# A change to a kernel

A Trainium2 kernel in raw Bass. Each change is traced through the code before it is run; then its result is given, and at the end why.

## The inputs

From the reference program:

~~~python
D_MODEL = 2048
BATCH = 1
SEQ = 256
DEPTH = 1
GRID_W = 64
CTX_LEN = 256
N_MIXERS = 3
N_MOD = 6
MLP_HIDDEN = 4 * D_MODEL
NORM_EPS = 1e-6
FNET_GROUPS = 8
FNET_GROUP_DIM = D_MODEL // FNET_GROUPS
HGRN_EXPAND = 128
HGRN_HEADS = D_MODEL // HGRN_EXPAND
HGRN_DK = HGRN_EXPAND
HGRN_DV = D_MODEL // HGRN_HEADS
HGRN_F = HGRN_HEADS * HGRN_DK
HGRN_CHUNK = 16
DIFF_HEAD_DIM = 128
DIFF_HEADS = D_MODEL // (2 * DIFF_HEAD_DIM)
DIFF_V_DIM = 2 * DIFF_HEAD_DIM
Q_BLOCK = 128
ROPE_BASE = 10000.0
F32 = jnp.float32
HEAD_DIM = 128
D_MIX = D_MODEL
GLA_HEADS = D_MIX // 2 // HEAD_DIM
GLA_DK = HEAD_DIM // 2
GLA_DV = HEAD_DIM
GLA_RANK = 16
GLA_TAU = 16.0
GLA_CHUNK = 64
FOX_HEADS = D_MIX // 4 // HEAD_DIM
FOX_BLOCK = 128
MEM_HEADS = 4
MEM_TOKENS = 256
N_OUT_HEADS = GLA_HEADS + FOX_HEADS + MEM_HEADS
D_FF = 4 * D_MODEL
EPS = 1e-6
_drawn_inputs = setup_inputs
def setup_inputs(seed=0):
    out = dict(first_inputs(seed))
    for name, value in second_inputs(seed + 1).items():
        if name != "x":
            out[name + "_2"] = value
    return out
def setup_inputs(seed=0):
    import zlib
    import numpy as np
    out = dict(_drawn_inputs(seed))
    spreads = {}
    factors = {'b_mod': 3.461,
     'attn_norm_g_2': 3.87,
     'fox_q_norm_g_2': 8.0,
     'fox_k_norm_g_2': 8.0,
     'mem_norm_g_2': 8.0,
     'mem_q_norm_g_2': 8.0,
     'mem_k_norm_g_2': 8.0,
     'out_norm_g_2': 6.7,
     'mlp_norm_g_2': 12.086}
    for name, (base, spread) in spreads.items():
        noise = np.random.default_rng([zlib.crc32(name.encode()), seed]).standard_normal(out[name].shape)
        drawn = base * np.exp(spread * noise) if base else spread * noise
        out[name] = __import__('jax').numpy.asarray(drawn.astype(out[name].dtype))
    for name, factor in factors.items():
        out[name] = (out[name] * factor).astype(out[name].dtype)
    return out
~~~

## The kernel

This version passes the check below. Parts that the changes do not touch are left out, as marked.

~~~python
from contextlib import ExitStack
import concourse.bass as bass
import numpy as np
from concourse import mybir
F32 = mybir.dt.float32
F32R = mybir.dt.float32r
U8 = mybir.dt.uint8
ALU = mybir.AluOpType
ACT = mybir.ActivationFunctionType
AX = mybir.AxisListType
P = 128
D = 2048
S = 256
HALVES = S // P
KT = D // P
FF = 4 * D
GC = 512
CH = 8
RAW = 8
FIRST = 12
QT = FF // D
# ... lines 22 to 27 stand in the diff
G1_QUADS = tuple(n for n in range(32) if n // QUAD not in (1, 7))
SH1_QUADS = tuple(n for n in range(32) if n // QUAD in (2, 6))
SH2_QUADS = tuple(n for n in range(32) if n // QUAD in (1, 2, 4, 5))
# ... lines 31 to 39 left out
VROW = dict(c=0, ng0=16, ng2=32, attn=48, mem=64, mlp=80, out=96, gab=112, fqg=116, fkg=117, mqg=118, mkg=119)
VROWS = 120
def program(nc, x, c, w_mod, b_mod, norm_g, w_mlp_in, w_mlp_out, fnet_w_out, mem, attn_g, w_in, gla_w2, gla_b,
# ... lines 43 to 45 left out
    with ctx:
        sems = {}
        def sem(name):
            if name not in sems:
                sems[name] = ctx.enter_context(nc.semaphore(name))
            return sems[name]
        BASE = 16512
        KB = 1024
        O_WH, O_RAW = 0, 32 * KB
        O_H, O_XT, O_U, O_Y = 80 * KB, 96 * KB, 128 * KB, 160 * KB
# ... lines 56 to 58 left out
        def at(name, shape, dt, offset):
            return nc.alloc_sbuf_tensor_at(name, shape, dt, offset=BASE + offset)
        def const(name, shape, dt, size=4):
            n = int(np.prod(shape[1:])) * size
            t = at(name, shape, dt, const_at[0])
            const_at[0] += (n + 31) // 32 * 32
            assert const_at[0] <= 207 * KB + 800
            return t
        raw = at("raw", [P, FIRST, MODC], F32, O_RAW)
        raw_y = at("raw_y", [P, 4, MODC], F32, O_Y)
        raw_u = at("raw_u", [P, 2, MODC], F32, O_U + 24 * KB)
        wh = at("wh", [P, CH, 2, GC], F32R, O_WH)
        wl = at("wl", [P, FIRST, 2, GC], F32R, O_RAW)
        wl_u = at("wl_u", [P, 2, 2, GC], F32R, O_U + 24 * KB)
        h = at("h", [P, HALVES, D], F32, O_H)
        xt = at("xt", [P, KT, 2, S], F32R, O_XT)
        u = at("u", [P, KT, 2, S], F32R, O_U)
        y = at("y", [P, HALVES, D], F32, O_Y)
        acc = [at(f"acc{i}", [P, D], F32, o) for i, o in enumerate((O_ACC0, O_ACC1))]
        tmp = at("tmp", [P, 4, S], F32, O_TMP)
        slot = at("slot", [P, MODC], F32, O_SLOT)
        xn = at("xn", [P, 2, HALVES, D], F32R, O_U)
        junk = at("junk", [P, D], F32, O_U)
        acc2 = at("acc2", [P, D], F32, O_U + 16 * KB)
        x1t = at("x1t", [P, KT, S], F32, O_U)
# ... lines 84 to 90 stand in the diff
        rbc = at("rbc", [P, S], F32, O_SLOT + 2 * KB)
        zt = at("zt", [P, HALVES, GC], F32, O_RAW + RAW * 4 * KB)
        tok = at("tok", [P, HALVES, GC], F32, O_TMP)
        dfth = at("dfth", [P, 2, 2 * S], F32R, O_TMP)
        dftl = at("dftl", [P, 2, 2 * S], F32R, O_SLOT)
        AU = O_U
        qg, kg, bg, eg, qd, kd, soff = (at(n, [P, 4, S], F32, AU + i * 4 * KB)
                                        for i, n in enumerate(("qg", "kg", "bg", "eg", "qd", "kd", "soff")))
        gat, ffz, fft, fc = (at(n, [64, S], F32, AU + (28 + i) * KB) for i, n in enumerate(("gat", "ffz", "fft", "fc")))
        wsh = at("wsh", [P, KT, 64], F32R, AU + 16 * KB)
        wsl = at("wsl", [P, KT, 64], F32R, AU + 20 * KB)
        pf = at("pf", [P, 8, S], F32, AU + 16 * KB)
        pm = at("pm", [P, 8, S], F32, AU + 24 * KB)
        fq, fk, fv, mq = (at(n, [P, 4, S], F32, O_H + i * 4 * KB) for i, n in enumerate(("fq", "fk", "fv", "mq")))
        pt = at("pt", [P, 4, 2, S], F32, O_H)
        ot = at("ot", [P, 4, HALVES, GC], F32, O_Y)
        sd = at("sd", [P, 16, P], F32, O_Y + 8 * KB)
# ... lines 108 to 110 left out
        w2 = at("w2", [16, GC], F32, O_ACC1 + 4 * KB)
        mk = at("mk", [P, 4, S], F32, O_ACC1)
        mv = at("mv", [P, HALVES, GC], F32, O_ACC1 + 4 * KB)
        mask = at("mask", [P, HALVES, S], F32, O_SLOT)
        fcq = at("fcq", [P, 8], F32, O_SLOT + 3 * KB)
        head_sq = [at(f"head_sq{i}", [P, 8, P], F32, O_RAW + RAW * 4 * KB + i * 8 * KB) for i in range(2)]
        fcb = at("fcb", [P, 4, S], F32, O_RAW + RAW * 4 * KB + 4 * KB)
        bias = at("bias", [P, 8, S], F32, O_RAW + RAW * 4 * KB + 8 * KB)
        ident = const("ident", [P, P], F32)
        ones = const("ones", [P, P], F32)
        vrow = const("vrow", [P, P], F32)
        vt = const("vt", [P, VROWS], F32)
        lmask = const("lmask", [P, 8, P], U8, 1)
# ... lines 124 to 135 stand in the diff
        mk_dram = nc.dram_tensor("mk_spill", [P, 4 * S], F32).ap()
        mv_dram = nc.dram_tensor("mv_spill", [P, HALVES * GC], F32).ap()
        fc_dram = nc.dram_tensor("fc_spill", [4, S], F32).ap()
        h_dram = nc.dram_tensor("h_spill", [P, HALVES * D], F32).ap()
        def rows(w):
            return w.rearrange("(kt p) n -> p kt n", p=P)
        def flat(ap):
            return ap.rearrange("p a b -> p (a b)")
        def v(name, n=1, i=0):
            return vt[:, VROW[name] + i:VROW[name] + i + n]
# ... lines 146 to 150 left out
        C_ML1 = C_SH2 + MODN + HEAD
        G_MEM, G_FN, G_ML1 = 0, 2, 2 + GQ
# ... lines 153 to 158 stand in the diff
                ("chunk", 2), ("tile", 22), ("tile", 23), ("chunk", 3), ("tile", 24), ("chunk", 4), ("tile", 25), ("tile", 26),
                ("chunk", 5), ("tile", 27), ("chunk", 6), ("tile", 28), ("tile", 29), ("tile", 30), ("tile", 31), ("chunk", 7)]
# ... lines 161 to 210 left out
        def row_loads(engine, part):
            vec_rows = [("c", c[0], KT), ("ng0", norm_g[0, 0], KT), ("ng2", norm_g[0, 2], KT), ("attn", attn_g, KT),
# ... lines 213 to 217 left out
            for dst, src in rows_of[part::2]:
                engine.dma_start(dst, src).then_inc(sem(f"rows_in{part}"), 16)
        block = ctx.enter_context(nc.Block())
        @block.sync
        def _(sp):
            def load(cc, view):
                s, use = slot_of(cc)
                before = USES[s][use - 2] if use > 1 else None
                if before in CHUNK_AT:
                    sp.wait_ge(sem("chunk_used"), CHUNK_AT[before] + 1)
# ... lines 228 to 234 stand in the diff
            def raw_slot(s, view):
                return tile_at(s) if len(view.shape) == 2 else tile_at(s).rearrange("p (t n) -> p t n", t=2)
            def mod_view(vec, n):
                kt, half = mod_part(n)
                return w_mod[0, kt * P:(kt + 1) * P, vec * D + half * MODC:vec * D + (half + 1) * MODC]
            def weight(w, i, col):
                return rows(w)[:, 2 * i:2 * i + 2, col:col + GC]
            sp.dma_start(y[:, :, :], mem[0].rearrange("(a p) d -> p a d", p=P)).then_inc(sem("mem_in"), 16)
            row_loads(sp, 1)
            sp.dma_start(h[:, :, :], x[0].rearrange("(a p) d -> p a d", p=P)).then_inc(sem("x_in"), 16)
# ... lines 245 to 272 left out
            def ring_group(m0, view_of, part=range(CH)):
                for i in part:
                    sp.wait_ge(sem("chunk_used"), m0 + (i - RAW + 1))
# ... lines 276 to 301 left out
            def store(g, half=slice(0, HALVES)):
                cols = slice(g * GC, (g + 1) * GC)
                sp.dma_start(out[0].rearrange("(a p) d -> p a d", p=P)[:, half, cols], h[:, half, cols]).then_inc(sem("stored"), 16)
            for g in range(GQ - 1):
                sp.wait_ge(sem("evacuated"), G_ML2 + 2 * QT * GQ - GQ + g + 1)
                store(g)
            sp.wait_ge(sem("half_out"), 2)
            store(GQ - 1, slice(0, 1))
            sp.wait_ge(sem("evacuated"), G_ML2 + 2 * QT * GQ)
            store(GQ - 1, slice(1, HALVES))
            sp.wait_ge(sem("stored"), 16 * (GQ + 1))
        @block.gpsimd
        def _(pool):
            pool.memset(ones[:, :], 1.0).then_inc(sem("const_set"), 1)
            pool.memset(eps[:, :], EPS).then_inc(sem("const_set"), 1)
            def seed(n, a, vec):
# ... lines 318 to 320 left out
                pool.dma_start(t[0:1, :], b_mod[0:1, vec * D:(vec + 1) * D]).then_inc(sem(f"acc{a}_seeded"), 16)
# ... lines 322 to 330 left out
            pool.dma_start(mk_dram, flat(mkt[:, :, :])).then_inc(sem("mk_spilled"), 16)
            pool.wait_ge(sem("evacuated"), 2)
# ... lines 333 to 339 stand in the diff
            seed(5, 2, 3)
            pool.wait_ge(sem("evacuated"), G_ML1)
            seed(6, 0, 5)
            with pool.Fori(0, QT * GQ) as n2:
                for half in range(2):
# ... lines 345 to 348 left out
                    pool.dma_start(slot[:, :], rows(w_mod[0])[:, bass.ds(n2, 1), 5 * D + half * MODC:5 * D + (half + 1) * MODC]
# ... lines 350 to 364 left out
            pool.dma_start(h_dram, flat(h[:, :, :])).then_inc(sem("h_spilled"), 16)
# ... lines 366 to 370 left out
            pool.dma_start(flat(mk[:, :, :]), mk_dram).then_inc(sem("mkv_in"), 16)
            pool.dma_start(flat(mv[:, :, :]), mv_dram).then_inc(sem("mkv_in"), 16)
# ... lines 373 to 381 left out
            pool.dma_start(flat(h[:, :, :]), h_dram).then_inc(sem("h_back"), 16)
        @block.tensor
        def _(pe):
            mm = nc.tensor.matmul
            def T_chunk(G, i, wide, s, split, beside=None, bank=None, at=None):
# ... lines 387 to 389 left out
                def high(t, j):
                    kt = 2 * i + t
                    mm(ps[:, 4 * par + j, :], wh[:, at, t, j * P:(j + 1) * P], flat(xt[:, kt, :, :]), start=kt == 0, stop=kt == KT - 1,
                       skip_group_check=True)
# ... lines 394 to 433 left out
            def transposes(build, src, rounds=range(4), drained=None):
                for half in range(HALVES):
                    pe.wait_ge(sem("dg_ready"), 2 * build + half + 1)
                for r in rounds:
                    if build == 0 and r:
                        pe.wait_ge(sem("xt_ready"), r)
                    elif r >= 2:
                        if drained is None:
# ... lines 442 to 452 left out
            for part in range(2):
                pe.wait_ge(sem(f"rows_in{part}"), 16 * ((N_ROWS + 1 - part) // 2))
# ... lines 455 to 474 left out
            def mod_sum(a, bank, halves=(0, 1), kts=None, end=True):
                for kt in kts or range(8 * halves[0], 8 * halves[-1] + 8):
                    last = mm(ps[:, bank, kt:kt + 1], (acc[0], acc[1], acc2)[a][:, kt * P:(kt + 1) * P], ones[:, 0:1], start=True, stop=True,
                              skip_group_check=True)
                if end:
                    last.then_inc(sem("mod_mm"), 1)
            def keep_busy(n, bank):
                for _ in range(n):
                    mm(ps[:, bank, 0:P], ident[:, :], ident[:, :], start=True, stop=True)
            def tok_bank(g):
                return 4 if g == 7 else 4 + 2 * (g % 2)
            def dft_tokens(g, beside=None):
                if g >= 2:
# ... lines 488 to 498 stand in the diff
                                beside(n)
                last.then_inc(sem("dft_t"), 1)
# ... lines 501 to 535 left out
            for i in range(CH):
# ... lines 537 to 544 left out
                N_chunk(G_MEM + 1, i, xt, False, *early(CH + i), beside={
                    1: sum_pair(0, 7, range(4)), 2: sum_pair(0, 7, range(4, 8)), 5: sum_pair(1, 1, range(4))}.get(i))
                sh1_rows(CH + i)
                if i == 3:
                    pe.wait_ge(sem("mksq_ready"), 1)
                    pe.wait_ge(sem("tok_out"), 7)
# ... lines 551 to 570 stand in the diff
            pe.wait_ge(sem("mk_ln"), 1)
# ... lines 572 to 581 stand in the diff
            pe.wait_ge(sem("rows_folded"), 5)
            def gate_rows(k, banks, a=0):
                for n, b in enumerate(banks):
                    last = mm(ps[:, b, :], ones[:, :], acc[a][:, n * GC:(n + 1) * GC], start=True, stop=True)
                last.then_inc(sem("gate_mm"), 1)
# ... lines 587 to 596 stand in the diff
            pe.wait_ge(sem("slot_used"), 2)
            for n in (KT - 1, MODN - 1):
                pe.wait_ge(*mod_used(mod_c(C_FN, n)))
# ... lines 600 to 885 left out
        def _(act):
# ... lines 887 to 894 left out
            def hi(i, landed, used):
# ... lines 896 to 898 left out
                A(flat(wh[:, i, :, :]), tile_at(landed[0]), ACT.Copy).then_inc(sem("w_hi"), 1)
# ... lines 900 to 908 left out
            def root(n):
                act.wait_ge(sem("ssm_ready"), n)
                A(srt[:, :], ssm[:, :], ACT.Sqrt, bias=eps[:, 0:1], scale=1.0 / D).then_inc(sem("rooted"), 1)
# ... lines 912 to 920 left out
            A(vtmp[:, :], v("c", KT), ACT.Exp, scale=-1.0).then_inc(sem("c_exp"), 1)
# ... lines 922 to 935 left out
            A(xn[:, 0, 0, :], h[:, 0, :], ACT.Copy, scale=rstd[:, 0:1]).then_inc(sem("xn_hi"), 1)
            act.wait_ge(sem("consts_in"), 16 * N_CONSTS)
            A(dfth[:, :, :], dft_raw[:, :, :], ACT.Copy).then_inc(sem("dft_hi"), 1)
            A(xn[:, 0, 1, :], h[:, 1, :], ACT.Copy, scale=rstd[:, 1:2]).then_inc(sem("xn_hi"), 1)
            xt_hi(0, v("mem", KT), (1,))
            def tok_out(g):
# ... lines 942 to 948 stand in the diff
                    hi_static(0)
                    hi_static(1)
# ... lines 951 to 958 left out
            A(flat(mksq[:, :, :]).rearrange("p (b n) -> p b n", b=2), ps[:, 0:2, :], ACT.Square).then_inc(sem("mksq_ready"), 1)
            A(flat(mkt[:, :, :]).rearrange("p (b n) -> p b n", b=2), ps[:, 0:2, :], ACT.Copy).then_inc(sem("evacuated"), 1)
            for m in range(CH + 4, 2 * CH):
                hi_static(m)
                if m == 2 * CH - 3:
                    act.wait_ge(sem("mk_mm"), 1)
                    A(flat(mksq[:, :, :]).rearrange("p (b n) -> p b n", b=2), ps[:, 4:6, :], ACT.Ln, bias=eps[:, 0:1],
                      scale=1.0 / P).then_inc(sem("mk_ln"), 1)
                    act.wait_ge(sem("mk_ln"), 1)
                    A(mksq[:, :, :], mksq[:, :, :], ACT.Exp, scale=-0.5).then_inc(sem("mk_root"), 1)
            act.wait_ge(sem("chunk_used"), 2 * CH)
# ... lines 970 to 1001 stand in the diff
            A(tmp[:, 0, 0:1], eps[:, 0:1], ACT.Sqrt)
            for g in range(GQ):
# ... lines 1004 to 1013 left out
            def h_squares(n0, ns=range(4), piece=1):
                for n in ns:
                    a, b = divmod(n, 2)
                    act.wait_ge(sem("h_piece"), n0 + piece * (n + 1))
                    A(flat(tmp[:, :, :]), h[:, a, b * 1024:(b + 1) * 1024], ACT.Square,
# ... lines 1019 to 1023 left out
            for r in range(4):
                act.wait_ge(sem("turned"), 4 + r + 1)
                for j in range(4):
                    kt = 4 * r + j
                    last = A(x1t[:, kt, :], ps[:, 4 + 2 * (r % 2) + j // 2, (j % 2) * S:(j % 2 + 1) * S], ACT.Copy,
                             scale=a2[:, kt:kt + 1])
# ... lines 1030 to 1043 left out
            def out_hi(g):
                def step(j):
                    if j == 1:
                        act.wait_ge(sem("turned"), 12 + g + 1)
                        for n in range(4):
                            kt = 4 * g + n
                            last = A(xt[:, kt, 0, :], ps[:, 6 + n // 2, (n % 2) * S:(n % 2 + 1) * S], ACT.Copy,
                                     scale=v("mlp", 1, kt))
                        last.then_inc(sem("xt_hi"), 1)
                return step
            def mlp_quarter(G0, ups, q, first=None, last=False):
                def up(p, e, between=None):
# ... lines 1056 to 1058 left out
                    A(tmp[:, :, :], ps[:, b0:b0 + 4, S:2 * S], ACT.Copy).then_inc(sem("up_lo"), 1)
                    act.wait_ge(sem("up_sq"), q * 4 + p * 2 + (ups + e + 1))
                    A(u[:, bass.ds(p * 8 + 4 * e, 4), 0, :], tmp[:, :, :], ACT.Copy).then_inc(sem("u_hi"), 1)
                def first_pair():
# ... lines 1063 to 1071 left out
                    A(tmp[:, :, :], ps[:, 0:4, S:2 * S], ACT.Copy).then_inc(sem("up_lo"), 1)
                    act.wait_ge(sem("up_sq"), 1)
                    A(u[:, 0:4, 0, :], tmp[:, :, :], ACT.Copy).then_inc(sem("u_hi"), 1)
# ... lines 1075 to 1078 left out
                    A(flat(tmp[:, :, :]).rearrange("p (b n) -> p b n", b=2), ps[:, 6:8, :], ACT.Copy).then_inc(sem("up_lo"), 1)
                    act.wait_ge(sem("evacuated"), G0 + 2)
                    A(u[:, 4:8, 0, :], tmp[:, :, :], ACT.Copy).then_inc(sem("u_hi"), 1)
# ... lines 1082 to 1116 left out
            def last_squares(a):
# ... lines 1118 to 1121 left out
                A(flat(tmp[:, 0:2, :]), y[:, a, D - GC:], ACT.Square, accum_out=ssq[:, a, 3:4]).then_inc(sem("ysq"), 1)
            def raw_hi(r, js=range(4)):
                act.wait_ge(sem("turned"), 8 + r + 1)
                for j in js:
                    kt = 4 * r + j
                    last = A(xt[:, kt, 0, :], ps[:, RAW_TURN[r] + j // 2, (j % 2) * S:(j % 2 + 1) * S], ACT.Copy,
                             scale=v("attn", 1, kt))
# ... lines 1129 to 1150 left out
            A(wsh[:, :, :], wsr[:, :, :], ACT.Copy).then_inc(sem("ws_hi"), 1)
            def lvl_exp(n):
                act.wait_ge(sem("lvl_d"), n + 1)
                A(eg[:, :, :], eg[:, :, :], ACT.Exp, scale=1.0 / GLA_TAU).then_inc(sem("lvl_e"), 1)
            def head_factor(name, ready, value, bank, scale_of):
# ... lines 1156 to 1168 left out
                A(factor[name][:, :], factor[name][:, :], ACT.Ln, bias=eps[:, 0:1], scale=1.0 / P).then_inc(sem("head_ln"), 1)
                act.wait_ge(sem("head_ln"), n)
                A(factor[name][:, :], factor[name][:, :], ACT.Exp, scale=-0.5).then_inc(sem("head_root"), 1)
# ... lines 1172 to 1176 left out
            def head_in(name, dst, bank, gain):
                act.wait_ge(sem("tok_turn"), HEAD_INS.index(name) + 1)
                A(flat(dst[:, :, :]).rearrange("p (b n) -> p b n", b=2), ps[:, bank:bank + 2, :], ACT.Copy,
                  scale=v(gain)).then_inc(sem("head_in"), 1)
            def gate_hi(n):
                act.wait_ge(sem("gate_turn"), n + 1)
                for j in range(4):
                    last = A(u[:, 4 * n + j, 0, :], ps[:, GATE_BANK[n] + j // 2, (j % 2) * S:(j % 2 + 1) * S], ACT.Copy,
                             scale=v("out", 1, 4 * n + j))
# ... lines 1186 to 1199 left out
            def gate_exp(k):
# ... lines 1201 to 1203 left out
                A(gt[:, :, :], gt[:, :, :], ACT.Exp, scale=-1.0).then_inc(sem("gate_e"), 1)
# ... lines 1205 to 1267 left out
        def _(dve):
            V = nc.vector
            steps = [0]
            def link(ins):
                steps[0] += 1
                ins.then_inc(sem("dve_step"), 1)
                dve.wait_ge(sem("dve_step"), steps[0])
            def lo(i, s, hi_value):
                dve.wait_ge(sem("w_hi"), hi_value)
                V.tensor_tensor(flat(low_at(s)), tile_at(s), flat(wh[:, i, :, :]).bitcast(F32),
                                ALU.subtract).then_inc(sem("w_lo"), 1)
# ... lines 1279 to 1286 left out
            def gemv(vec, c0, n, a):
# ... lines 1288 to 1296 left out
                V.scalar_tensor_tensor(out=t, in0=tile_at(s), scalar=siluc[:, kt:kt + 1], in1=t,
                                       op0=ALU.mult, op1=ALU.add).then_inc(mod_used(mod_c(c0, n))[0], 1)
            folds = [0]
            def fold(vec, c0, half, a, bank):
# ... lines 1301 to 1304 left out
                V.scalar_tensor_tensor(out=t, in0=ps[:, bank:bank + 2, :], scalar=1.0 / QP, in1=t,
                                       op0=ALU.mult, op1=ALU.add).then_inc(sem("rows_folded"), 1)
                folds[0] += 1
                summed[vec, half] = (sem("rows_folded"), folds[0])
            def mean(parts, n, done, value, half=slice(0, HALVES), meanwhile=None):
                dve.wait_ge(sem(done), value)
                V.tensor_reduce(ssm[:, half], ssq[:, half, 0:parts], AX.X, ALU.add).then_inc(sem("ssm_ready"), 1)
# ... lines 1312 to 1338 left out
            V.tensor_tensor(siluc[:, :], v("c", KT), vtmp[:, :], ALU.mult).then_inc(sem("silu_ready"), 1)
            dve.wait_ge(sem("silu_ready"), 1)
            V.tensor_copy(silu32[:, :, :], siluc[:, :].rearrange("p (k o) -> p k o", o=1).to_broadcast([P, KT, QP])).then_inc(sem("silu_ready"), 1)
# ... lines 1342 to 1345 left out
            def normed_lo(a):
                dve.wait_ge(sem("xn_hi"), a + 1)
                V.scalar_tensor_tensor(out=xn[:, 1, a, :], in0=h[:, a, :], scalar=rstd[:, a:a + 1],
                                       in1=xn[:, 0, a, :].bitcast(F32), op0=ALU.mult,
                                       op1=ALU.subtract).then_inc(sem("xn_lo"), 1)
            for n in range(MODN):
                if n == 6:
# ... lines 1353 to 1356 left out
                    V.tensor_tensor(dftl[:, :, :], dft_raw[:, :, :], dfth[:, :, :].bitcast(F32),
                                    ALU.subtract).then_inc(sem("dft_lo"), 1)
# ... lines 1359 to 1367 left out
            for m in range(2 * CH):
# ... lines 1369 to 1378 left out
                if m % CH == CH - 1:
                    fold("sh1", C_MEM, m // CH, 1, 6)
# ... lines 1381 to 1432 stand in the diff
            gemv("g1", C_G1, MODN - 1, 0)
            fold("g1", C_G1, 1, 0, 4)
            dve.wait_ge(sem("acc1_seeded"), 32)
            def gate(k, banks, slot0, halves=(0, 1)):
                dve.wait_ge(sem("gate_mm"), k + 1)
                for half in halves:
                    dve.wait_ge(sem("slot_in"), 16 * (slot0 + half + 1))
                    t = acc[0][:, half * MODC:(half + 1) * MODC].rearrange("p (b n) -> p b n", b=2)
                    V.tensor_tensor(t, ps[:, banks[half]:banks[half] + 2, :],
                                    slot[:, :].rearrange("p (b n) -> p b n", b=2), ALU.mult).then_inc(sem("slot_used"), 1)
                    dve.wait_ge(sem("slot_used"), slot0 + half + 1)
# ... lines 1444 to 1449 left out
            for g in range(GQ):
                G = G_FN + g
                for i in range(CH):
                    if g == 0 and i < AHEAD:
# ... lines 1454 to 1461 stand in the diff
                gemv("sc2", C_FN, n, 1)
            def residual(n):
                a, b = divmod(n, 2)
                cols = slice(b * 1024, (b + 1) * 1024)
                V.scalar_tensor_tensor(out=h[:, a, cols], in0=y[:, a, cols], scalar=rstd[:, a:a + 1],
                                       in1=h[:, a, cols], op0=ALU.mult, op1=ALU.add).then_inc(sem("h_piece"), 1)
            dve.wait_ge(sem("acc2_seeded"), 16)
            def shift_half(half):
                dve.wait_ge(sem("mod_mm"), 4 + half)
                k8 = slice(8 * half, 8 * half + 8)
                V.tensor_copy(s2[:, k8], ps[:, 4 if half else 2, k8]).then_inc(sem("a2_ready"), 1)
# ... lines 1473 to 1490 left out
            V.tensor_tensor(a2[:, :], v("ng2", KT), vtmp[:, :], ALU.mult).then_inc(sem("a2_ready"), 1)
# ... lines 1492 to 1510 left out
            def mlp_quarter(G0, ups, q, side, onto, first=False, last=False):
                def side_chunk(p, e, down):
# ... lines 1513 to 1516 left out
                    V.scalar_tensor_tensor(out=t, in0=slot[:, :], scalar=siluc[:, bass.ds(q * 4 + p + 2 * down, 1)], in1=t,
                                           op0=ALU.mult, op1=ALU.add).then_inc(sem("slot_used"), 1)
                def up(p, e, between=None, squared=1):
# ... lines 1520 to 1524 left out
                    V.tensor_tensor(tmp[:, :, :], ps[:, b0:b0 + 4, 0:S], tmp[:, :, :], ALU.add).then_inc(sem("evacuated"), 1)
# ... lines 1526 to 1530 left out
                    V.tensor_tensor(u[:, w, 1, :], tmp[:, :, :], u[:, w, 0, :].bitcast(F32),
                                    ALU.subtract).then_inc(sem("u_lo"), 1)
                def first_pair():
# ... lines 1534 to 1542 left out
                    V.tensor_tensor(tmp[:, :, :], ps[:, 0:4, 0:S], tmp[:, :, :], ALU.add).then_inc(sem("evacuated"), 1)
# ... lines 1544 to 1547 left out
                    V.tensor_tensor(u[:, 0:4, 1, :], tmp[:, :, :], u[:, 0:4, 0, :].bitcast(F32), ALU.subtract).then_inc(sem("u_lo"), 1)
# ... lines 1549 to 1556 left out
                    V.tensor_tensor(u[:, 4:8, 1, :], tmp[:, :, :], u[:, 4:8, 0, :].bitcast(F32),
                                    ALU.subtract).then_inc(sem("u_lo"), 1)
# ... lines 1559 to 1568 left out
                def down(p, e, tail=False):
# ... lines 1570 to 1589 left out
                    if tail:
                        for a in range(HALVES):
# ... lines 1592 to 1595 left out
                            V.scalar_tensor_tensor(out=onto[:, a, D - GC:], in0=ps[:, b0 + a, :], scalar=rsq[:, a:a + 1],
                                                   in1=onto[:, a, D - GC:], op0=ALU.mult,
                                                   op1=ALU.add).then_inc(sem("evacuated" if a else "half_out"), 1)
                        return
                    dve.wait_ge(sem("chunk_used"), q * 64 + p * 16 + CH * (G0 + 4 + e + 1))
                    cols = bass.ds(p * 1024 + e * GC, GC)
# ... lines 1602 to 1638 left out
            def summed_half(a):
# ... lines 1640 to 1643 left out
                V.tensor_tensor(y[:, a, D - GC:], y[:, a, D - GC:], ps[:, 4 * ((G_WIN - 1) % 2) + a, :],
                                ALU.add).then_inc(sem("evacuated" if a else "half_out"), 1)
            def raw_residual(a, r):
                cols = slice(r * GC, (r + 1) * GC)
# ... lines 1648 to 1739 left out
            def lvl_pre(n):
# ... lines 1741 to 1748 left out
                V.tensor_tensor(ek, ref, b1, ALU.subtract).then_inc(sem("lvl_d"), 1)
# ... lines 1750 to 1779 left out
            V.tensor_scalar(ffz[32:36, :], ffz[32:36, :], foxb[32:36, 0:1], None, ALU.add).then_inc(sem("gat_ready"), 1)
# ... lines 1781 to 1789 left out
            def gate_steps(k):
                n = k - 8
                def step(j):
# ... lines 1793 to 1798 left out
                    if j == (2 if k < 11 else 0):
                        dve.wait_ge(sem("gate_ln"), n + 1)
                        dve.wait_ge(sem("evacuated"), G_WIN + k + 1)
                        V.scalar_tensor_tensor(out=gt[:, :, :], in0=zt[:, :, :], scalar=0.0, in1=gt[:, :, :], op0=ALU.min,
                                               op1=ALU.subtract).then_inc(sem("gate_log"), 1)
# ... lines 1804 to 1811 left out
            def forget_sums(j):
                if j == 4:
# ... lines 1814 to 1822 left out
                    V.tensor_tensor_scan(fc[32:36, P:S], ones[32:36, :], fft[32:36, P:S], fc[32:36, P - 1:P],
                                         ALU.mult, ALU.add).then_inc(sem("fc_ready"), 1)
# ... lines 1825 to 1893 left out
            for g in range(GQ):
# ... lines 1895 to 1899 left out
                cols = slice(g * GC, (g + 1) * GC)
                V.tensor_tensor(h[:, :, cols], h[:, :, cols], ps[:, (0, 2, 0, 4)[g]:(0, 2, 0, 4)[g] + 2, :],
                                ALU.add).then_inc(sem("evacuated"), 1)
# ... lines 1903 to 1910 left out
HEAD_NORMS = ("fq", "fk", "o0", "mq", "o1", "fo", "mo")
HEAD_OUTS = ("o0", "o1", "fo", "mo")
# ... lines 1913 to 1920 stand in the diff
def shape_constants():
    n = np.arange(S)
# ... lines 1923 to 1949 left out
~~~

## The check

Each version is built for the chip and then run in the instruction-level simulator with its race detector on. The run must end, and the outputs must be finite and agree with the reference within bounds. A version can fail by a data race, a semaphore race, a deadlock, NaN or inf, wrong values, a read of memory that it has not written, or a refusal by the build. The simulator fills memory that was never written with NaN and refuses most reads of bytes that still belong to an earlier tile.

## Change 1, to the kernel above

~~~diff
--- before.py
+++ after.py
@@ -22,6 +22,8 @@
 GQ = D // GC
 MODC = 1024
 MODN = KT * D // MODC
+NF = S // 2 + 1
+PAIRS = 4
 QUAD = 4
 QP = P // QUAD
 SC1_QUADS = tuple(n for n in range(32) if n // QUAD not in (3, 7))
@@ -84,7 +86,7 @@
         mkt = at("mkt", [P, 4, S], F32, O_Y)
         mksq = at("mksq", [P, 4, S], F32, O_Y + 4 * KB)
         mvt = at("mvt", [P, HALVES, GC], F32, O_WH + (CH - 1) * 4 * KB)
-        praw = at("praw", [P, 2, HALVES, D], F32, O_U)
+        praw = at("praw", [P, 2, 2, 2 * PAIRS, S], F32, O_U)
         pdft = at("pdft", [P, 2, 2, 2, 2 * S], F32R, O_Y)
         dft_raw = at("dft_raw", [P, 2, 2 * S], F32, O_ACC1)
         lmask_raw = at("lmask_raw", [P, 8 * P], F32, O_ACC1 + 4 * KB)
@@ -124,12 +126,11 @@
         foxb = const("foxb", [64, 1], F32)
         eps = const("eps", [P, 1], F32)
         silu32 = const("silu32", [P, KT, QP], F32)
-        siluc, a1, na1, s1, a2, s2, vtmp = (const(n, [P, KT], F32)
-                                            for n in ("siluc", "a1", "na1", "s1", "a2", "s2", "vtmp"))
+        siluc, a1, s1, a2, s2, vtmp = (const(n, [P, KT], F32) for n in ("siluc", "a1", "s1", "a2", "s2", "vtmp"))
         ssq = const("ssq", [P, HALVES, 4], F32)
         ssm, srt, rstd, rsq = (const(n, [P, HALVES], F32) for n in ("ssm", "srt", "rstd", "rsq"))
         dg = const("dg", [P, HALVES, P], F32)
-        dc = const("dc", [P, 2], F32)
+        dc = const("dc", [P, 4], F32)
         mx, nmx, sm, rs = (const(n, [P, 8], F32) for n in ("mx", "nmx", "sm", "rs"))
         factor = {n: const("factor_" + n, [P, 8], F32) for n in HEAD_NORMS}
         ps = ctx.enter_context(nc.psum_tensor("ps", [P, 8, 512], F32))
@@ -153,6 +154,22 @@
         G_WIN = G_ML1 + 2 * QT * GQ
         G_WO = G_WIN + 12
         G_ML2 = G_WO + GQ
+        def freqs(t):
+            return t.rearrange("p (c n) -> p c n", c=2)
+        def cos_part(q, dt, z, g):
+            return pdft[:, q % 2, dt, z, g * NF:(g + 1) * NF]
+        def sin_part(q, dt, z, g):
+            return pdft[:, q % 2, dt, z, 2 * NF + g * (NF - 2):2 * NF + (g + 1) * (NF - 2)]
+        def pair_bank(q):
+            return 6 * (q % 2)
+        def fm(q):
+            return praw[:, :, 1, 2 * q:2 * q + 2, :].rearrange("p d g n -> p g d n")
+        def fmq(q):
+            return praw[:, :, 0, 2 * q:2 * q + 2, 1:NF - 1].rearrange("p d g n -> p g d n")
+        def turned_rows(q, z):
+            return xt[:, 4 * q:4 * q + 4, z, :].rearrange("p (g d) n -> p g d n", g=2)
+        def even_sums(q, cols):
+            return ps[:, pair_bank(q):pair_bank(q) + 2, 0:2 * NF].rearrange("p d (g n) -> p g d n", g=2)[:, :, :, cols]
         def fn_bank(g):
             return 2 - 2 * (g % 2)
         TAIL = [("chunk", 0), ("tile", 16), ("tile", 17), ("tile", 18), ("tile", 19), ("chunk", 1), ("tile", 20), ("tile", 21),
@@ -228,7 +245,7 @@
                 elif before is not None:
                     sp.wait_ge(*mod_used(before))
                 elif s >= FIRST + 4:
-                    sp.wait_ge(sem("p_lo"), 8)
+                    sp.wait_ge(sem("fm_lo"), PAIRS)
                 elif s >= FIRST:
                     sp.wait_ge(sem("h_piece"), 4)
                 sp.dma_start(raw_slot(s, view), view).then_inc(sem(f"raw_landed{s}"), 16)
@@ -333,7 +350,7 @@
             pool.dma_start(mv_dram, flat(mvt[:, :, :])).then_inc(sem("mv_spilled"), 16)
             pool.wait_ge(sem("p_lo"), 1)
             seed(4, 1, 4)
-            pool.wait_ge(sem("dft_d"), 8)
+            pool.wait_ge(sem("fm_lo"), PAIRS)
             side_gain(0, 1, 0)
             pool.wait_ge(sem("slot_used"), 1)
             side_gain(1, 1, 1)
@@ -488,11 +505,11 @@
                     pe.wait_ge(sem("tok_out"), g if g == 7 else g - 1)
                 n = -1
                 for dt in range(2):
-                    o = ps[:, tok_bank(g) + dt, :]
+                    o = freqs(ps[:, tok_bank(g) + dt, 0:2 * (NF + 1)])
                     d0 = (2 * g + dt) * P
                     for half in range(HALVES):
                         for z, t in ((0, dfth), (0, dftl), (1, dfth)):
-                            last = mm(o, xn[:, z, half, d0:d0 + P], t[:, half, :], start=half == 0 and z == 0 and t is dfth,
+                            last = mm(o, xn[:, z, half, d0:d0 + P], freqs(t[:, half, :])[:, :, 0:NF + 1], start=half == 0 and z == 0 and t is dfth,
                                       stop=half == 1 and z == 1, skip_group_check=True)
                             n += 1
                             if beside and n < KT // 2:
@@ -551,20 +568,20 @@
                     for n in range(2):
                         last = mm(ps[:, 4 + n, :], ones[:, :], flat(mksq[:, 2 * n:2 * n + 2, :]), start=True, stop=True)
                     last.then_inc(sem("mk_mm"), 1)
-            def dft_features(g):
-                pe.wait_ge(sem("p_lo"), g + 1)
-                if g >= 2:
-                    pe.wait_ge(sem("fm_lo"), g - 1)
+            def dft_features(q):
+                pe.wait_ge(sem("p_lo"), q + 1)
+                if q >= 2:
+                    pe.wait_ge(sem("fm_sum"), q - 1)
                 for dq in range(2):
-                    o = ps[:, g % 2, dq * S:(dq + 1) * S]
+                    o = ps[:, pair_bank(q) + dq, :]
                     for kt in range(2):
                         for part in range(2):
                             lhs = slice(part * S + dq * P, part * S + (dq + 1) * P)
-                            mv_ = slice(part * S, (part + 1) * S)
-                            start = dq == 0 and kt == 0 and part == 0
-                            mm(o, dfth[:, kt, lhs], pdft[:, g % 2, kt, 0, mv_], start=start, stop=False, skip_group_check=True)
-                            mm(o, dftl[:, kt, lhs], pdft[:, g % 2, kt, 0, mv_], start=False, stop=False, skip_group_check=True)
-                            last = mm(o, dfth[:, kt, lhs], pdft[:, g % 2, kt, 1, mv_], start=False,
+                            cols = slice(2 * NF, 2 * S) if part else slice(0, 2 * NF)
+                            start = kt == 0 and part == 0
+                            mm(o[:, cols], dfth[:, kt, lhs], pdft[:, q % 2, kt, 0, cols], start=start, stop=False, skip_group_check=True)
+                            mm(o[:, cols], dftl[:, kt, lhs], pdft[:, q % 2, kt, 0, cols], start=False, stop=False, skip_group_check=True)
+                            last = mm(o[:, cols], dfth[:, kt, lhs], pdft[:, q % 2, kt, 1, cols], start=False,
                                       stop=kt == 1 and part == 1, skip_group_check=True)
                 last.then_inc(sem("dft_d"), 1)
             pe.wait_ge(sem("rows_folded"), 4)
@@ -572,10 +589,9 @@
             dft_tokens(7, sum_pair(1, 1, range(4, 8)))
             pe.wait_ge(sem("evacuated"), 2)
             mod_rows("g1", C_G1, 0, 2)
-            for g in range(8):
-                dft_features(g)
-                if g in G1_ROWS_AT:
-                    n = G1_ROWS_AT[g]
+            for q in range(PAIRS):
+                dft_features(q)
+                for n in G1_ROWS_AT[q]:
                     if n == KT:
                         pe.wait_ge(sem("tok_out"), 8)
                     mod_rows("g1", C_G1, n, 2 if n < KT else 4)
@@ -587,10 +603,10 @@
             for g in range(GQ):
                 bank_free(G_FN + g)
                 for i in range(CH):
-                    if g == 0:
-                        pe.wait_ge(sem("fm_lo"), i + 1)
+                    if g == 0 and i % 2 == 0:
+                        pe.wait_ge(sem("fm_lo"), i // 2 + 1)
                     N_chunk(G_FN + g, i, xt, False, *early(CH * (G_FN + g) + i), fn_bank(g))
-                    if (g, i) == (0, 4):
+                    if (g, i) == (0, 6):
                         pe.wait_ge(sem("rows_folded"), 6)
                         pe.wait_ge(sem("mod_out"), 2)
                         gate_rows(0, (4, 5, 6, 7))
@@ -942,7 +958,7 @@
                 act.wait_ge(sem("dft_t"), g + 1)
                 b = 4 if g == 7 else 4 + 2 * (g % 2)
                 for dt in range(2):
-                    last = A(praw[:, dt, :, g * S:(g + 1) * S], ps[:, b + dt, :].rearrange("p (a n) -> p a n", a=2), ACT.Copy)
+                    last = A(praw[:, dt, :, g, 0:NF], freqs(ps[:, b + dt, 0:2 * (NF + 1)])[:, :, 0:NF], ACT.Copy)
                 last.then_inc(sem("tok_out"), 1)
             for g in range(6):
                 if g == 5:
@@ -970,32 +986,39 @@
             A(mvt[:, :, :], ps[:, 2:4, :], ACT.Copy).then_inc(sem("evacuated"), 1)
             act.wait_ge(sem("a1_ready"), 1)
             act.wait_ge(sem("tok_out"), 7)
-            def p_hi(g):
-                if g == 7:
+            def p_hi(q):
+                if q == PAIRS - 1:
                     act.wait_ge(sem("tok_out"), 8)
-                if g == 0:
+                if q == 0:
                     act.wait_ge(sem("mk_spilled"), 16)
-                elif g >= 2:
-                    act.wait_ge(sem("dft_d"), g - 1)
-                for dt in range(2):
-                    kt = 2 * g + dt
-                    A(pdft[:, g % 2, dt, 0, 1:S], praw[:, dt, 0, g * S + 1:(g + 1) * S], ACT.Identity, scale=a1[:, kt:kt + 1])
-                    last = A(pdft[:, g % 2, dt, 0, S:2 * S], praw[:, dt, 1, g * S:(g + 1) * S], ACT.Identity, scale=na1[:, kt:kt + 1])
+                elif q >= 2:
+                    act.wait_ge(sem("dft_d"), q - 1)
+                for g in range(2):
+                    for dt in range(2):
+                        kt = 2 * (2 * q + g) + dt
+                        A(cos_part(q, dt, 0, g)[:, 1:NF], praw[:, dt, 0, 2 * q + g, 1:NF], ACT.Identity, scale=a1[:, kt:kt + 1])
+                        last = A(sin_part(q, dt, 0, g), praw[:, dt, 1, 2 * q + g, 1:NF - 1], ACT.Identity, scale=a1[:, kt:kt + 1])
                 last.then_inc(sem("p_hi"), 1)
-            def fm_hi(g):
-                act.wait_ge(sem("dft_d"), g + 1)
-                A(xt[:, 2 * g:2 * g + 2, 0, :], ps[:, g % 2, :].rearrange("p (a b) -> p a b", a=2),
-                  ACT.Copy).then_inc(sem("fm_hi"), 1)
+            def fm_parts(q):
+                act.wait_ge(sem("dft_d"), q + 1)
+                A(fm(q)[:, :, :, 0:NF:NF - 1], even_sums(q, slice(0, NF, NF - 1)), ACT.Copy)
+                A(fmq(q), ps[:, pair_bank(q):pair_bank(q) + 2, 2 * NF:2 * S].rearrange("p d (g n) -> p g d n", g=2),
+                  ACT.Copy).then_inc(sem("fm_part"), 1)
+            def fm_hi(q):
+                act.wait_ge(sem("fm_sum"), q + 1)
+                A(turned_rows(q, 0), fm(q), ACT.Copy).then_inc(sem("fm_hi"), 1)
             p_hi(0)
-            for g in range(8):
-                if g < 7:
-                    p_hi(g + 1)
-                if g == 0:
+            p_hi(1)
+            for q in range(PAIRS):
+                if q == 0:
                     tok_out(7)
-                if g == 6:
+                fm_parts(q)
+                if q + 2 < PAIRS:
+                    p_hi(q + 2)
+                if q == PAIRS - 1:
                     hi_static(CH * G_FN)
-                fm_hi(g)
-                if g == 6:
+                fm_hi(q)
+                if q == PAIRS - 1:
                     hi_static(CH * G_FN + 1)
             hi_static(CH * G_FN + 2)
             hi_static(CH * G_FN + 3)
@@ -1381,52 +1404,61 @@
                 if m == 12:
                     mod_vector(1, vtmp[:, :], 7)
                     link(V.tensor_scalar(vtmp[:, :], vtmp[:, :], 1.0, None, ALU.add))
-                    link(V.tensor_tensor(a1[:, :], v("ng0", KT), vtmp[:, :], ALU.mult))
-                    V.tensor_scalar(na1[:, :], a1[:, :], -1.0, None, ALU.mult).then_inc(sem("a1_ready"), 1)
+                    V.tensor_tensor(a1[:, :], v("ng0", KT), vtmp[:, :], ALU.mult).then_inc(sem("a1_ready"), 1)
+                    dve.wait_ge(sem("a1_ready"), 1)
             dve.wait_ge(sem("acc0_seeded"), 32)
-            def p_lo_rest(g):
-                dve.wait_ge(sem("p_hi"), g + 1)
+            def p_lo_rest(q):
+                dve.wait_ge(sem("p_hi"), q + 1)
+                for g in range(2):
+                    for dt in range(2):
+                        kt = 2 * (2 * q + g) + dt
+                        for out_, hi_, in_ in ((cos_part(q, dt, 1, g)[:, 1:NF], cos_part(q, dt, 0, g)[:, 1:NF], praw[:, dt, 0, 2 * q + g, 1:NF]),
+                                               (sin_part(q, dt, 1, g), sin_part(q, dt, 0, g), praw[:, dt, 1, 2 * q + g, 1:NF - 1])):
+                            V.scalar_tensor_tensor(out=out_, in0=in_, scalar=a1[:, kt:kt + 1], in1=hi_.bitcast(F32),
+                                                   op0=ALU.mult, op1=ALU.subtract)
+            def p_lo_first(q):
+                if q:
+                    dve.wait_ge(sem("p_lo"), q)
                 for dt in range(2):
-                    kt = 2 * g + dt
-                    for w, o, n, t in ((0, 1, S, a1), (1, 0, S, na1)):
-                        V.scalar_tensor_tensor(out=pdft[:, g % 2, dt, 1, w * S + o:w * S + n], in0=praw[:, dt, w, g * S + o:g * S + n],
-                                               scalar=t[:, kt:kt + 1], in1=pdft[:, g % 2, dt, 0, w * S + o:w * S + n].bitcast(F32),
-                                               op0=ALU.mult, op1=ALU.subtract)
-            def p_lo_first(g):
-                if g:
-                    dve.wait_ge(sem("p_lo"), g)
-                for dt in range(2):
-                    kt = 2 * g + dt
-                    last = V.tensor_scalar(dc[:, dt:dt + 1], praw[:, dt, 0, g * S:g * S + 1], a1[:, kt:kt + 1],
-                                           s1[:, kt:kt + 1], ALU.mult, ALU.add)
+                    for g in range(2):
+                        kt = 2 * (2 * q + g) + dt
+                        last = V.tensor_scalar(dc[:, 2 * dt + g:2 * dt + g + 1], praw[:, dt, 0, 2 * q + g, 0:1], a1[:, kt:kt + 1],
+                                               s1[:, kt:kt + 1], ALU.mult, ALU.add)
                 link(last)
-                hi0, lo0 = (pdft[:, g % 2, :, z, 0:1].rearrange("p a b -> p (a b)") for z in range(2))
-                link(V.tensor_copy(hi0, dc[:, :]))
-                V.tensor_tensor(lo0, dc[:, :], hi0.bitcast(F32), ALU.subtract).then_inc(sem("p_lo"), 1)
-            def p_lo(g):
-                p_lo_rest(g)
-                p_lo_first(g)
+                hi0, lo0 = (pdft[:, q % 2, :, z, 0:2 * NF].rearrange("p d (g n) -> p d g n", g=2)[:, :, :, 0] for z in range(2))
+                dc0 = dc[:, :].rearrange("p (d g) -> p d g", d=2)
+                link(V.tensor_copy(hi0, dc0))
+                V.tensor_tensor(lo0, dc0, hi0.bitcast(F32), ALU.subtract).then_inc(sem("p_lo"), 1)
             p_lo_rest(0)
+            p_lo_rest(1)
             dve.wait_ge(sem("mod_mm"), 2)
             V.tensor_scalar(s1[:, :], ps[:, 1, 0:KT], float(S), None, ALU.mult).then_inc(sem("mod_out"), 1)
             dve.wait_ge(sem("mod_out"), 2)
             p_lo_first(0)
+            p_lo_first(1)
             gemv("g1", C_G1, 4, 0)
             gemv("g1", C_G1, 5, 0)
-            def fm_lo(g):
-                dve.wait_ge(sem("fm_hi"), g + 1)
-                V.tensor_tensor(xt[:, 2 * g:2 * g + 2, 1, :], ps[:, g % 2, :].rearrange("p (a b) -> p a b", a=2),
-                                xt[:, 2 * g:2 * g + 2, 0, :].bitcast(F32), ALU.subtract).then_inc(sem("fm_lo"), 1)
-            for g in range(8):
-                if g < 7:
-                    p_lo(g + 1)
-                for n in G1_AT[g]:
+            def fm_sum(q):
+                dve.wait_ge(sem("fm_part"), q + 1)
+                t = fm(q)
+                V.tensor_tensor(t[:, :, :, 1:NF - 1], even_sums(q, slice(1, NF - 1)), fmq(q), ALU.subtract)
+                V.tensor_tensor(t[:, :, :, S - 1:NF - 1:-1], even_sums(q, slice(1, NF - 1)), fmq(q),
+                                ALU.add).then_inc(sem("fm_sum"), 1)
+            def fm_lo(q):
+                dve.wait_ge(sem("fm_hi"), q + 1)
+                V.tensor_tensor(turned_rows(q, 1), fm(q), turned_rows(q, 0).bitcast(F32), ALU.subtract).then_inc(sem("fm_lo"), 1)
+            for q in range(PAIRS):
+                fm_sum(q)
+                if q + 2 < PAIRS:
+                    p_lo_rest(q + 2)
+                    p_lo_first(q + 2)
+                for n in G1_AT[q]:
                     gemv("g1", C_G1, n, 0)
-                if g == 3:
+                if q == 2:
                     fold("g1", C_G1, 0, 0, 2)
-                if g == 7:
+                if q == PAIRS - 1:
                     lo_static(CH * G_FN)
-                fm_lo(g)
+                fm_lo(q)
             for i in range(1, AHEAD):
                 lo_static(CH * G_FN + i)
                 gemv("g1", C_G1, G1_ALONE + i - 1, 0)
@@ -1454,8 +1486,8 @@
                         continue
                     lo_static(CH * G + i)
                     gemv("sc2", C_FN, CH * g + i - AHEAD, 1)
-                    if (g, i) in ((0, 6), (1, 1)):
-                        gate(0, (4, 6), 0, (g,))
+                    if (g, i) in ((1, 0), (1, 1)):
+                        gate(0, (4, 6), 0, (i,))
                     if g and i == 3:
                         y_block(g - 1)
             for n in range(MODN - AHEAD, MODN):
@@ -1913,8 +1945,8 @@
 HEAD_INS = ("fq", "fk", "mq")
 N_ROWS = 13
 N_CONSTS = 3
-G1_ROWS_AT = {1: 8, 2: 12, 3: 16, 4: 20, 5: 24}
-G1_AT = [(6, 7), (), (), (), (), (), (), ()]
+G1_ROWS_AT = [(), (8,), (12,), (16, 20, 24)]
+G1_AT = [(6, 7), (), (), ()]
 _INS = ["x", "c", "w_mod", "b_mod", "norm_g", "w_mlp_in", "w_mlp_out", "fnet_w_out", "mem_2", "attn_norm_g_2", "w_in_2",
         "gla_a_w2_2", "gla_a_b_2", "fox_f_b_2", "fox_q_norm_g_2", "fox_k_norm_g_2", "mem_norm_g_2", "w_mem_kv_2",
         "mem_q_norm_g_2", "mem_k_norm_g_2", "out_norm_g_2", "w_out_2", "mlp_norm_g_2", "w_up_2", "w_down_2"]
~~~

### Trace

1. Hunks in order.
 - NF = 129, PAIRS = 4.
 - `praw` becomes [P,2,2,8,256]. `na1` goes and `dc` becomes [P,4].
 - New views over `pdft`, `praw`, `xt` and `ps`.
 - SP waits `fm_lo` 4 for slots 16 and 17 (was `p_lo` 8). Pool waits `fm_lo` 4 before `side_gain` (was `dft_d` 8).
 - `dft_tokens` computes 130 columns per part.
 - `dft_features` works on pairs, banks 0,1 or 6,7.
 - G1 row schedule and `gate_rows` position move; `fm_lo` is waited at even i.
 - `tok_out`, `p_hi`, new `fm_parts`, `fm_hi` on ScalarE.
 - `a1_ready`, `p_lo_*`, new `fm_sum`, `fm_lo`, the fold and the gate position on VectorE.

2. Layout. `praw` is 2·2·8·256·4 = 32 KiB, as before. It lies on `xn`, also 32 KiB. Does `tok_out(g)` overwrite live `xn`? It writes dt·16K + c·8K + g·1K, columns 0..128. In `xn` that is z=dt, half=c, features 256g..256g+128, the group `dft_t` g+1 has just finished reading. Later groups use other columns. Closed.

3. `pdft` columns: cos g at 129g..129g+128, so 0..257. Sin g at 258+127g, so 258..511. Writers for each z: 1..128 and 130..257 by `p_hi`/`p_lo_rest`, 0 and 129 by `p_lo_first` (`[:, :, :, 0]` of the g,n split), sin in full. Nothing unwritten is read. `dc` index 2·dt+g matches `"p (d g)"`. Constants shrink by 64 bytes; `dc` stays within one 32-byte unit.

4. Token matmul: output view 2×130 over 260 contiguous columns, moving view 2×130 of the 2×256 table. Shapes agree, and ScalarE copies 0:129 of each half. The contraction is unchanged.

5. Feature matmul, q=0, dq=0, bank 0. The first matmul is cos, start=True, columns 0:258. Does the sin half, never started, add to stale data? The PSUM page of the Trainium skill says `first_mm` clears bits over the whole bank and an unflagged write overwrites where the bit is clear. So sin columns 258:512 overwrite at kt=0, dfth, then accumulate. dq=1 has its own bank and its own start. Closed.

6. Arithmetic. Before, sin carried −a1, giving C·Pc − S·Ps. Now odd = S·(a1·Ps); n=1..127 takes even − odd. The mirror S−n has the same Pc and opposite Ps, so even + odd. `S - 1:NF - 1:-1` gives 255 down to 129, 127 entries, paired with 1..127. Columns 0 and 128 have zero sine and take even only. The s1 shift lands only at column 0. All 256 columns of `fm` are written. Correct values, provided the builder accepts a negative-step slice. The DVE page allows step ±1.

7. Operands: VectorE `fm_sum` has one PSUM input and one SBUF input, three free dims, fp32. `fm_parts` reads PSUM on ScalarE. F32R outputs of `tensor_copy` and activations are as before. SBUF inputs all start at partition 0.

8. `praw` hazards. `fm_parts(q)` overwrites c=0 columns 1..127 of rows 2q,2q+1 and c=1 columns 0,128. Has VectorE finished reading them? `p_lo` q+1 follows all reads of that pair, PE waits `p_lo` q+1, and ScalarE waits `dft_d` q+1. Closed. `fm_sum` waits `fm_part`; `fm_hi` waits `fm_sum`; `fm_lo` waits `fm_hi`.

9. `pdft` reuse. `p_hi(2)` waits `dft_d` 1 and `p_hi(3)` waits `dft_d` 2, so PE is done with that half. `p_lo_first(2)` follows `p_lo_rest(2)`, which waits `p_hi` 3. `dc` reuse waits `p_lo` q. `p_hi(3)` reads groups 6,7 and waits `tok_out` 8. `a1` is guarded on VectorE by the new wait at 1, and ScalarE still needs 1.

10. PSUM banks. q=0 uses 0,1: mk is evacuated before `evacuated` 2; s1 reads bank 1 before `p_lo` 1. q=1 uses 6,7: tokens g=5 drained under `tok_out` 7, the sh1 fold is under `rows_folded` 4, and bank 7's vector produced a1 before `p_lo` 2. q=2 waits `fm_sum` 1, q=3 waits `fm_sum` 2, covering both engines' reads. G1 rows use 2,3 and 4,5; n=16 waits `tok_out` 8. `gate_rows` writes 4..7 at (0,6), after `fm_lo` 4, hence after all reads of 6,7, and after `rows_folded` 6. FN g=0 writes banks 2,3: does the fold at q=2 precede it? `lo_static(16)`, needed by that chunk, follows the fold on VectorE. Closed.

11. Progress. ScalarE: p_hi 0, p_hi 1, tok_out 7, fm_parts 0 (needs `dft_d` 1, which needs `p_lo` 1; VectorE reaches it after `p_hi` 2). PE issued tokens 7 earlier. Middle, q=1: PE needs `p_lo` 2, given before the loop; VectorE sum 1, then p_lo_rest(3) needs `p_hi` 4, given after `dft_d` 2. Last: dft 3 needs `p_lo` 4 and `fm_sum` 2; fm_lo(3) needs `hi_static(16)`. No circle.

12. Can SP's wait on `fm_lo` 4 stand ahead of the load of chunk 16, needed before fm_lo(3)? The slot table is left out. In the passing code `p_lo` 8 needs `p_hi` 8, then `dft_d` 6, which follows `mod_rows` n=20. So tiles through 23 load before that wait. Every tile up to 15 is therefore ahead, and chunk 0 likely. Rows 16,20,24 now run after dft 3's `dft_d`; rows 20 and 24 do not gate `fm_lo` 4. Likely closed.

13. Row coverage: 0, 8, 12, 16, 20, 24 are the same quads. The fold of half 0 at q=2 uses rows 12, issued after dft 2 with no later dependency.

14. Other bytes. `slot` overlays `dftl`; pool's wait on `fm_lo` 4 follows the last matmul. `raw_u` and `acc2` lie over dt=1 of `praw`, last read by fm_lo(3), which both waits cover.

15. `xt`: pair q is kt 4q..4q+3, chunks 2q and 2q+1; PE waits at even i for i//2+1. i=6 waits 4. Right.

16. Gate: halves 0 and 1 at (1,0),(1,1); `gate_mm` comes from (0,6), slot loads from `fm_lo` 4 and `slot_used` 1, and y_block(0) is at (1,3). No wait points backward.

17. Weighed: the riskiest new access is the mirrored write into `praw` while its c=0 half is reused; `fm_part` and `fm_sum` order it. Residual doubt lies in the negative slice at build and in left-out waits on the old counts of 8. The forecast is a pass.

Verdict before the run: it passes the check (chance of passing: 80 in 100).

### Result

The version passed the check. It also gave the right result on a Trainium2 chip.

## Why change 1 passed

A near version read memory that it had not written, or went out of bounds:

~~~text
RuntimeError: Attempt to read data for sbuf tensor xn_63 (id: 20) accessed memory that's potentially conflicting with
  - praw_70 (line 62, 
~~~

From that version to this one (the hunks that bear on the fault; 3 others are left out):

~~~diff
--- before.py
+++ after.py
@@ -87,7 +87,5 @@
         mksq = at("mksq", [P, 4, S], F32, O_Y + 4 * KB)
         mvt = at("mvt", [P, HALVES, GC], F32, O_WH + (CH - 1) * 4 * KB)
-        praw = at("praw", [P, 2, 2, 2 * PAIRS, NF], F32, O_U)
-        fm = at("fm", [P, 2, 4, S], F32, O_U + 24 * KB)
-        fmq = at("fmq", [P, 2, 2, NF - 2], F32, O_U + 20 * KB)
+        praw = at("praw", [P, 2, 2, 2 * PAIRS, S], F32, O_U)
         pdft = at("pdft", [P, 2, 2, 2, 2 * S], F32R, O_Y)
         dft_raw = at("dft_raw", [P, 2, 2 * S], F32, O_ACC1)
@@ -955,5 +959,5 @@
                 b = 4 if g == 7 else 4 + 2 * (g % 2)
                 for dt in range(2):
-                    last = A(praw[:, dt, :, g, :], freqs(ps[:, b + dt, 0:2 * (NF + 1)])[:, :, 0:NF], ACT.Copy)
+                    last = A(praw[:, dt, :, g, 0:NF], freqs(ps[:, b + dt, 0:2 * (NF + 1)])[:, :, 0:NF], ACT.Copy)
                 last.then_inc(sem("tok_out"), 1)
             for g in range(6):
~~~

The easiest place to break is the reuse of `xn` by `praw`, both at `O_U`. `tok_out` drains group g while `dft_tokens` has still to read later groups of `xn`.

With last dimension `S`, `praw[:, dt, :, g, 0:NF]` starts at dt·16 KiB + c·8 KiB + g·1 KiB. That is `xn` with z = dt, half = c, feature 256g, so only features of group g are overwritten. `act.wait_ge(sem("dft_t"), g + 1)` shows that PE has finished that group.

The near version packed rows at `NF`: 516 bytes per row, 4128 per part, 8256 per dt. Its `tok_out(0)` with dt = 0, c = 1 wrote bytes 4128 to 4643, which are features 1032 to 1160 of `xn` half 0, inside group 4. `dft_tokens(4)` waits for `tok_out` 3, so that write always came before its reads.

The message names a read of `xn` against `praw`; it is cut off before the instruction, so group 4 as the first failing read is likely. The rule comes from the message and the check: most reads of bytes now held by another tensor are refused. The overwrite itself follows from the offsets in the code. This version passed in the simulator and gave the right result on the chip.

The trace in hindsight. Step 2 decided it: it mapped `tok_out(g)` onto `xn` group by group and tied the write to `dft_t`, exactly what the near version broke. Step 17 ranked another `praw` reuse as riskier, but its reasons do not replace step 2.

Step 6 is false in "The DVE page allows step ±1": the Trainium skill's VectorE page gives step ±1 as a condition of the 2×_1P mode, not as a legality rule. The result settles that doubt, since the reversed slice built and gave right values.

Step 12 rested on the left-out slot table and load order. The pass shows no deadlock there, and no left-out wait on an old count of 8 that stops the run.

To carry over. When a tensor laid over a source still being read changes its row stride, compute the byte range each drain writes and check that it covers only the part of the source whose reads its wait has confirmed.
